# A change to a kernel

A Trainium2 kernel in Tile for eight cores. Each change is traced through the code before it is run; then its result is given, and at the end why.

## The inputs

From the reference program:

~~~python
D_MODEL = 1024
BATCH = 1
SEQ = 512
DEPTH = 1
N_HEADS_A = 8
HEAD_DIM = 64
WIDTH_A = N_HEADS_A * HEAD_DIM
KV_RANK = 128
IDX_HEADS = 8
IDX_DIM = 64
TOPK_MAX = 256
N_HEADS_B = 8
WIDTH_B = N_HEADS_B * HEAD_DIM
BLOCK_Q = 128
N_BUCKETS = 32
MAX_EXACT = N_BUCKETS // 2
MAX_DISTANCE = 128
ATTN_SCALE = HEAD_DIM ** -0.5
IDX_SCALE = (IDX_HEADS ** -0.5) * (IDX_DIM ** -0.5)
N_GROUPS = 4
EXPERTS_PER_GROUP = 8
N_EXPERTS = N_GROUPS * EXPERTS_PER_GROUP
D_EXPERT = 256
TOP_K_INNER = 2
PLE_DIM = 256
EPS = 1e-6
_COLS = [
    ("q_a", WIDTH_A),
    ("c_kv", KV_RANK),
    ("q_idx", IDX_HEADS * IDX_DIM),
    ("k_idx", IDX_DIM),
    ("w_idx", IDX_HEADS),
    ("qkv_b", 3 * WIDTH_B),
    ("gate_a", D_MODEL),
    ("gate_b", D_MODEL),
]
IN_COLS = sum(c for _, c in _COLS)
kernel_name = "hybrid_dsa_stickbreak_hmoe_block"
_drawn_inputs = setup_float32
def setup_float32(seed: int = 0) -> dict:
    key = jax.random.key(0)
    ks = jax.random.split(key, 24)
    f32 = jnp.float32
    def nrm(k, shape, fan_in):
        return jax.random.normal(k, shape, f32) * (fan_in ** -0.5)
    def gain(k, shape):
        return 1.0 + 0.05 * jax.random.normal(k, shape, f32)
    return {
        "x": jax.random.normal(ks[0], (BATCH, SEQ, D_MODEL), f32),
        "p": jax.random.normal(ks[1], (DEPTH, BATCH, SEQ, PLE_DIM), f32),
        "attn_norm": gain(ks[2], (DEPTH, D_MODEL)),
        "w_in": nrm(ks[3], (DEPTH, D_MODEL, IN_COLS), D_MODEL),
        "kv_norm": gain(ks[4], (DEPTH, KV_RANK)),
        "w_uk": nrm(ks[5], (DEPTH, N_HEADS_A, KV_RANK, HEAD_DIM), KV_RANK),
        "w_uv": nrm(ks[6], (DEPTH, N_HEADS_A, KV_RANK, HEAD_DIM), KV_RANK),
        "rel_bias": 0.5 * jax.random.normal(ks[7], (N_BUCKETS, N_HEADS_A), f32),
        "w_branch_a": nrm(ks[8], (DEPTH, WIDTH_A, D_MODEL), WIDTH_A),
        "w_branch_b": nrm(ks[9], (DEPTH, WIDTH_B, D_MODEL), WIDTH_B),
        "w_out": nrm(ks[10], (DEPTH, D_MODEL, D_MODEL), D_MODEL),
        "ffn_norm": gain(ks[11], (DEPTH, D_MODEL)),
        "w_r1": nrm(ks[12], (DEPTH, D_MODEL, N_GROUPS), D_MODEL),
        "b_r1": 0.01 * jax.random.normal(ks[13], (DEPTH, N_GROUPS), f32),
        "w_r2": nrm(ks[14], (DEPTH, N_GROUPS, D_MODEL, EXPERTS_PER_GROUP), D_MODEL),
        "b_r2": 0.01 * jax.random.normal(ks[15], (DEPTH, N_GROUPS, EXPERTS_PER_GROUP), f32),
        "w_gate": nrm(ks[16], (DEPTH, N_EXPERTS, D_MODEL, D_EXPERT), D_MODEL),
        "w_up": nrm(ks[17], (DEPTH, N_EXPERTS, D_MODEL, D_EXPERT), D_MODEL),
        "w_down": nrm(ks[18], (DEPTH, N_EXPERTS, D_EXPERT, D_MODEL), D_EXPERT),
        "ple_norm": gain(ks[19], (DEPTH, D_MODEL)),
        "w_ple_gate": nrm(ks[20], (DEPTH, D_MODEL, D_MODEL), D_MODEL),
        "w_ple": nrm(ks[21], (DEPTH, PLE_DIM, D_MODEL), PLE_DIM),
        "final_norm": gain(ks[22], (D_MODEL,)),
    }
def setup_float32(seed=0):
    import zlib
    import numpy as np
    out = dict(_drawn_inputs(seed))
    spreads = {}
    factors = {'kv_norm': 3.131, 'b_r1': 8.0, 'b_r2': 6.96, 'ple_norm': 18.36}
    for name, (base, spread) in spreads.items():
        noise = np.random.default_rng([zlib.crc32(name.encode()), seed]).standard_normal(out[name].shape)
        drawn = base * np.exp(spread * noise) if base else spread * noise
        out[name] = jnp.asarray(drawn.astype(out[name].dtype))
    for name, factor in factors.items():
        out[name] = (out[name] * factor).astype(out[name].dtype)
    return out
def setup_inputs():
    return {k: jnp.asarray(v).astype(jnp.bfloat16) for k, v in setup_float32(0).items()}
~~~

## The kernel

This version passes the check below. Parts that the changes do not touch are left out, as marked.

~~~python
import math
import ml_dtypes
import numpy as np
import concourse.bass as bass
from concourse import mybir
from concourse.bass import AP
from concourse.kernels.custom_comms.mesh import tile_mesh_allgather_device as all_gather
from concourse.kernels.custom_comms.mesh import tile_mesh_alltoall_device as all_to_all
F32, BF, F16 = mybir.dt.float32, mybir.dt.bfloat16, mybir.dt.float16
ALU, ACTF, AX = mybir.AluOpType, mybir.ActivationFunctionType, mybir.AxisListType
CHIP = [list(range(8))]
EPS = 1e-6
BIG = 1e30
def D(name, ap):
    pass
def input_shard_spec():
    return {}
def _bucket(d):
    if d < 16:
        return max(d, 0)
    return min(31, 16 + int(math.log(d / 16) / math.log(8.0) * 16 + 1e-9))
SHARE = {}
# ... lines 23 to 30 left out
    def __init__(self):
        self.cols, self.at, self.n = [], {}, 0
    def add(self, name, a):
        full = np.zeros((128, a.shape[1]), np.float32)
        full[: a.shape[0]] = a
        self.at[name] = (self.n, a.shape[1])
        self.cols.append(full)
        self.n += a.shape[1]
    def array(self, dtype):
        return np.concatenate(self.cols, 1).astype(dtype)
def _tables():
# ... lines 42 to 54 left out
    cb.add("iota64", np.tile(np.arange(64) + 1, (128, 1)))
# ... lines 56 to 82 left out
    return ce, cb, cf, cm, neg0, oh
def kernel(tc, ins, outs):
    nc = tc.nc
    out = outs[0]
    pool = tc.sbuf_pool(name="sb", bufs=1)
    psum = tc.psum_pool(name="ps", bufs=1)
    with pool as sb, psum as pp, tc.manual_schedule():
        _body(tc, nc, ins, out, sb, pp)
def _body(tc, nc, ins, out, sb, pp):
    V, S, G, T, SP = nc.vector, nc.scalar, nc.gpsimd, nc.tensor, nc.sync
    def st(name, shape, dt=BF):
        return sb.tile(shape, dt, name=name, tag=SHARE.get(name, name))
    def pt(bank, name, shape, dt=F32):
        return pp.tile(shape, dt, name=name, tag="bank%d" % bank)
    def mm(o, l, r, start=True, stop=True):
        T.matmul(o, lhsT=l, rhs=r, start=start, stop=stop)
    BFN = ml_dtypes.bfloat16
# ... lines 100 to 109 left out
    def B(name, p0=0, p1=128):
        pk, tile_ = (ce_, ce) if name in ce_.at else (cb_, cb)
        a, n = pk.at[name]
        return tile_[p0:p1, a : a + n]
    n1 = cf_.at["pair"][0]
    def C(name, p0=0, p1=128):
        a, n = cf_.at[name]
        return cf[p0:p1, a : a + n]
    zz = st("zz", [128, 512])
    V.memset(zz[:], 0.0)
    def warm(n, bank=7, cols=512):
        w = pt(bank, "warm", [128, 512])
        for _ in range(n):
            mm(w[:, 0:cols], zz[:, 0:128], zz[:, 0:cols])
    def zero(bank):
        mm(bank, zz[:, 0:128], zz[:, 0 : bank.shape[1]], True, False)
    def flat(ap):
        return ap.rearrange("p a b -> p (a b)")
    S.preload_act_table_set("natural_log_exp_and_others")
    x = ins["x"][0]
    xo = x.rearrange("(i c j) d -> c i j d", i=4, c=8)
    win = ins["w_in"][0].rearrange("(k p) n -> p k n", p=128)
    SP.dma_start(out=ce[:], in_=cet[:])
    gn = st("gn", [8, 2, 128])
    S.dma_start(out=gn[:, 0], in_=ins["attn_norm"][0].rearrange("(k p) -> k p", p=128))
    SP.dma_start(out=cf[:, 0:n1], in_=cft[:, 0:n1])
    widx = st("widx", [128, 8, 584])
    SP.dma_start(out=widx[:, :, 512:584], in_=win[:, :, 1152:1224])
    pid = SP.partition_id()
    pidS = S.partition_id()
    x2 = st("x2", [64, 1024])
    for i in range(4):
        e, pe = (SP, pid) if i % 2 == 0 else (S, pidS)
        e.dma_start(out=x2[16 * i : 16 * i + 16], in_=xo[bass.ds(pe, 1), i].rearrange("o j d -> (o j) d"))
    for q in range(4):
        SP.dma_start(out=widx[:, 2 * q : 2 * q + 2, 0:512], in_=win[:, 2 * q : 2 * q + 2, 640:1152])
    SP.dma_start(out=cf[:, n1:], in_=cft[:, n1:])
    rb = st("rb", [32, 8])
    SP.dma_start(out=rb[:], in_=ins["rel_bias"][:])
    SP.dma_start(out=gn[:, 1], in_=ins["ffn_norm"][0].rearrange("(k p) -> k p", p=128))
    cmask = st("cmask", [112, 256], F32)
    SP.dma_start(out=cmask[:], in_=cmt[bass.ds(pid * 112, 112)])
    oh = st("oh", [32, 272])
    SP.dma_start(out=oh[:], in_=oht[:, bass.ds(pid * -16 + 112, 272)])
    wqkv = st("wqkv", [128, 8, 3, 64])
    def load_qkv(s):
        SP.dma_start(out=wqkv[:, :, s], in_=win[:, :, bass.ds(pid * 64 + (1224 + 512 * s), 64)])
    load_qkv(0)
    def tick(dst):
        V.tensor_copy(out=dst, in_=zz[0:1, 0:1])
    def power(dst):
        a, _ = cf_.at["neghalf"]
        G.tensor_tensor(out=dst, in0=dst, in1=cf[0 : dst.shape[0], a : a + dst.shape[1]], op=ALU.pow)
    def rstd(dst, src, n):
        V.tensor_scalar(out=dst, in0=src, scalar1=1.0 / n, scalar2=EPS, op0=ALU.mult, op1=ALU.add)
        power(dst)
    rw = st("rw", [128, 3, 240], F32)
    G.memset(rw[:], 0.0)
    warm(10)
    gcol = st("gcol", [128, 2, 8], F32)
    pg = pt(0, "pg", [128, 8], BF)
    T.transpose(out=pg[:], in_=gn[:, 0], identity=B("ident", 0, 8)[:, 0:8])
    V.tensor_copy(out=gcol[:, 0], in_=pg[:])
    hg = st("hg", [128, 8, 64], F32)
    hl = st("hl", [128, 8, 2, 64])
    px = pt(1, "px", [128, 8, 64], BF)
    for k in range(8):
        T.transpose(out=px[:, k], in_=x2[:, 128 * k : 128 * k + 128], identity=B("ident", 0, 64)[:, 0:64])
    warm(3)
    ss2 = st("ss2", [64, 1], F32)
    junk = st("junk", [64, 1024])
    S.activation(out=junk[:], in_=x2[:], func=ACTF.Square, accum_out=ss2[:])
    for hf in range(2):
        ks = slice(4 * hf, 4 * hf + 4)
        V.tensor_tensor(out=hg[:, ks], in0=px[:, ks], in1=gcol[:, 0, ks].unsqueeze(2).to_broadcast([128, 4, 64]), op=ALU.mult)
    r2 = st("r2", [64, 1], F32)
    rstd(r2[:], ss2[:], 1024)
    for hf in range(2):
        ks = slice(4 * hf, 4 * hf + 4)
        S.copy(out=hl[:, ks, 0], in_=hg[:, ks])
        V.tensor_tensor(out=hl[:, ks, 1], in0=hg[:, ks], in1=hl[:, ks, 0], op=ALU.subtract)
    pk = pt(2, "pk", [128, 2, 64])
# ... lines 192 to 196 left out
    V.tensor_scalar(out=rdg[:], in0=C("ident32", 0, 64)[:, 0:64], scalar1=r2[:], scalar2=None, op0=ALU.mult)
    prb = pt(5, "prb", [128, 64])
    mm(prb[:], C("ones", 0, 64), rdg[:])
    rbc = st("rbc", [128, 64], F32)
    S.copy(out=rbc[:], in_=prb[:])
    ks2 = st("ks2", [128, 2, 64], F32)
    V.tensor_tensor(out=ks2[:], in0=pk[:], in1=rbc[:].unsqueeze(1).to_broadcast([128, 2, 64]), op=ALU.mult)
    kto = st("kto", [128, 64], F32)
    V.tensor_tensor(out=kto[:], in0=ks2[:, 0], in1=ks2[:, 1], op=ALU.add)
    kta = st("kta", [128, 8, 64], F32)
    all_gather(tc, kta[:], kto[:], "R p f -> S p R f", replica_groups=CHIP, stream="k")
    hh = st("hh", [128, 8, 64])
    V.tensor_tensor(out=hh[:], in0=hg[:], in1=rbc[:].unsqueeze(1).to_broadcast([128, 8, 64]), op=ALU.mult)
    hta = st("hta", [128, 8, 8, 64])
    all_gather(tc, hta[:], hh[:], "R p k f -> S p R k f", replica_groups=CHIP, stream="h")
    G.tensor_copy(out=wqkv[0:1, 0, 1, 0:1], in_=hh[0:1, 0, 0:1])
    load_qkv(1)
    load_qkv(2)
    wac = st("wac", [128, 8, 640])
    for q in range(4):
        SP.dma_start(out=wac[:, 2 * q : 2 * q + 2], in_=win[:, 2 * q : 2 * q + 2, 0:640])
    gkv = st("gkv", [64, 128])
    SP.dma_start(out=gkv[:], in_=ins["kv_norm"][0:1].to_broadcast([64, 128]))
    wg = st("wg", [128, 8, 256])
    SP.dma_start(out=wg[:], in_=win[:, :, bass.ds(pid * 256 + 2760, 256)])
    pb = pt(5, "pb", [8, 272])
    bs = st("bs", [8, 272])
    bd = nc.dram_tensor("bias_rows", [128, 288], BF)
    tb = st("tb", [128, 256])
    warm(2)
    pq = pt(4, "pq", [128, 4, 2, 64])
    zero(pq[:].rearrange("p m s t -> p (m s t)"))
    def project_q(k):
        for m in range(4):
            mm(pq[:, m], widx[:, k, 128 * m : 128 * m + 128], hl[:, k], False, k == 7 and m == 3)
    project_q(0)
    project_q(1)
    for k in range(2, 8):
        project_q(k)
    mm(pb[:], rb[:], oh[:])
    for k in range(8):
        mm(pw8[:], flat(hl[:, k]), widx[:, k, 576:584], k == 0, k == 7)
    qlo = st("qlo", [128, 4, 64], F32)
    S.copy(out=qlo[:], in_=pq[:, :, 1])
    S.copy(out=bs[:], in_=pb[:])
    SP.dma_start(out=AP(bd, 0, [[288, 8], [8 * 288 + 1, 16], [1, 272]]), in_=bs[:].unsqueeze(1).to_broadcast([8, 16, 272]))
    SP.dma_start(out=tb[:], in_=AP(bd, 16, [[288, 128], [1, 256]]))
    SP.dma_start(out=cb[:], in_=cbt[:])
    qt = st("qt", [128, 4, 4, 16], F32)
    V.tensor_tensor(
        out=qt[:].rearrange("p i m j -> p m i j"),
        in0=pq[:, :, 0].rearrange("p m (i j) -> p m i j", i=4),
        in1=qlo[:].rearrange("p m (i j) -> p m i j", i=4),
        op=ALU.add,
    )
    ktv = kta[:].rearrange("p r (i j) -> p i r j", i=4)
    psc = pt(6, "psc", [112, 256])
    mm(psc[:], C("ident32", 0, 112)[:, 0:112], cmask[:], True, False)
    segs = [(1, 0, 256), (2, 0, 256), (2, 1, 128), (3, 0, 256), (3, 1, 256)]
    rels = {}
    def relu_scores(i):
        w = 128 * (i + 1)
        pr = pt(3 - i, "pr", [128, w])
        for e in range(2):
            h = slice(64 * e, 64 * e + 64)
            mm(pr[h], flat(qt[h, i]), ktv[h, 0 : i + 1])
        rels[i] = st("rel%d" % i, [128, w], F32)
        S.activation(out=rels[i][:], in_=pr[:], func=ACTF.Relu)
    relu_scores(3)
    w8 = st("w8", [128, 8], F32)
    V.tensor_copy(out=w8[:], in_=pw8[:])
    aw = st("aw", [128, 2, 4, 16], F32)
    for e in range(2):
        V.tensor_tensor(
            out=aw[:, e],
            in0=w8[:].rearrange("p (m e) -> p e m", e=2)[:, e].unsqueeze(2).to_broadcast([128, 4, 16]),
            in1=C("jmask").unsqueeze(1).to_broadcast([128, 4, 16]),
            op=ALU.mult,
        )
# ... lines 276 to 279 left out
    V.tensor_copy(out=whj[:], in_=pw[:])
    for i in (3, 2, 1):
        V.tensor_scalar(out=rw[:, i - 1, 112:128], in0=C("jmask"), scalar1=whj[:, i : i + 1], scalar2=None, op0=ALU.mult)
    relu_scores(1)
    for i in (3, 2, 1):
        for _, seg, sw in [s for s in segs if s[0] == i]:
            o = 112 - (64 * seg + 16 * (i - 1))
            mm(psc[:, 0:sw], rw[:, i - 1, o : o + 112], rels[i][:, 256 * seg : 256 * seg + sw], False, i == 1)
    s0 = st("s0", [112, 256], F32)
    S.copy(out=s0[:], in_=psc[:])
    D("s0", s0[:])
    s1 = st("s1", [112, 256], F32)
    top = st("top", [112, 128], F32)
    def topk(a, b, hooks={}):
        for r in range(a, b):
            src = psc if r == 0 else s1
            V.max(out=top[:, 8 * r : 8 * r + 8], in_=src[:])
            if r < 15:
                V.match_replace(out=s1[:], in_to_replace=top[:, 8 * r : 8 * r + 8], in_values=src[:], imm_value=-3e38)
            for dst in hooks.get(r, ()):
                tick(dst)
    wuk = st("wuk", [128, 8, 64])
    wuv = st("wuv", [128, 8, 64])
    wbb = st("wbb", [64, 8, 1024])
    wba = st("wba", [128, 4, 1024])
    wout = st("wout", [128, 8, 1024])
    xr = st("xr", [128, 512])
    neg0 = st("neg0", [128, 128])
    r1n = st("r1n", [8, 128, 4])
    r2n = st("r2n", [32, 128, 8])
    brt = st("brt", [128, 36])
    brn = st("brn", [128, 32])
    gbc = st("gbc", [128, 3, 512])
    pown = st("pown", [64, 256])
    wbv = ins["w_branch_b"][0].rearrange("(h d) n -> d h n", d=64)
    wav = ins["w_branch_a"][0].rearrange("(m p) n -> p m n", p=128)
    wov = ins["w_out"][0].rearrange("(k p) n -> p k n", p=128)
    topk(0, 16, {
        4: [xr[0:1, 0:1]],
        5: [wuk[0:1, 0, 0:1]],
        7: [wuv[0:1, 0, 0:1]],
        8: [wbb[0:1, 0, 0:1]],
        10: [wbb[0:1, 4, 0:1]],
        11: [wba[0:1, 0, 0:1]],
        13: [wba[0:1, 2, 0:1]],
        14: [wout[0:1, 0, 0:1]],
    })
    for n in range(2):
        SP.dma_start(out=xr[64 * n : 64 * n + 64], in_=x2[:, 512 * n : 512 * n + 512])
    SP.dma_start(out=r1n[:], in_=ins["w_r1"][0].rearrange("(k p) g -> k p g", p=128))
    for g in range(4):
        SP.dma_start(out=r2n[8 * g : 8 * g + 8], in_=ins["w_r2"][0, g].rearrange("(k p) e -> k p e", p=128))
    SP.dma_start(out=wuk[:], in_=ins["w_uk"][0].rearrange("h c d -> c h d"))
    SP.dma_start(out=neg0[:], in_=ngt[bass.ds(pid * 128, 128)])
    SP.dma_start(out=brt[:, 0:4], in_=ins["b_r1"][0:1].to_broadcast([128, 4]))
    SP.dma_start(out=brn[:], in_=ins["b_r2"].rearrange("o g e -> o (g e)").to_broadcast([128, 32]))
    SP.dma_start(out=wuv[:], in_=ins["w_uv"][0].rearrange("h c d -> c h d"))
    for q in range(2):
        SP.dma_start(out=wbb[:, 4 * q : 4 * q + 4], in_=wbv[:, 4 * q : 4 * q + 4])
    for s, nm_ in enumerate(("ffn_norm", "ple_norm", "final_norm")):
        for n in range(2):
            v = ins[nm_][0:1] if nm_ != "final_norm" else ins[nm_][:].unsqueeze(0)
            SP.dma_start(out=gbc[64 * n : 64 * n + 64, s], in_=v[:, 512 * n : 512 * n + 512].to_broadcast([64, 512]))
    for q in range(2):
        SP.dma_start(out=wba[:, 2 * q : 2 * q + 2], in_=wav[:, 2 * q : 2 * q + 2])
    def load_out(q):
        SP.dma_start(out=wout[:, 2 * q : 2 * q + 2], in_=wov[:, 2 * q : 2 * q + 2])
    load_out(0)
    wgu = st("wgu", [128, 4, 8, 512])
    def load_gu(g, s):
        src = ins[("w_gate", "w_up")[s]][0].rearrange("(g c) (k p) f -> c g p k f", c=8, p=128)
        tick(wgu[0:1, g, 0, 256 * s : 256 * s + 1])
        SP.dma_start(out=wgu[:, g, :, 256 * s : 256 * s + 256], in_=src[bass.ds(pid, 1), g].rearrange("o p k f -> (o p) k f"))
    hn = hta[:].rearrange("p r k (i j) -> p k i r j", i=4)
    pqk = pt(0, "pqk", [128, 512])
    for k in range(8):
        mm(pqk[:], flat(wqkv[:, k, 0:2]), hn[:, k], k == 0, k == 7)
    pv = pt(1, "pv", [64, 512])
    def project_v(a, b):
        for k in range(a, b):
            mm(pv[:], wqkv[:, k, 2], hn[:, k], k == 0, k == 7)
    qb = st("qb", [64, 512])
    kb = st("kb", [64, 512])
    S.mul(out=qb[:], in_=pqk[0:64], mul=0.125)
    S.copy(out=kb[:], in_=pqk[64:128])
    project_v(0, 5)
    pz, azt, spt, at = {}, {}, {}, {}
    for j in (3, 2, 1, 0):
        pz[j] = pt((6, 4, 3, 2)[j], "z%d" % j, [128, 512 - 128 * j])
        mm(pz[j][:], kb[:, 128 * j : 128 * j + 128], qb[:, 128 * j : 512], True, True)
        azt[j] = st("az%d" % j, [128, 512 - 128 * j], F32)
        spt[j] = st("sp%d" % j, [128, 2, 512 - 128 * j])
    project_v(5, 8)
    pc = pt(7, "pc", [64, 128])
    for k in range(8):
        mm(pc[:], hh[:, k], wac[:, k, 512:640], k == 0, k == 7)
    pgas = [pt((0, 5)[s], "pga", [128, 8, 64]) for s in range(2)]
    def gate_columns(s):
        for k in range(8):
            mm(pgas[s][:], wg[:, k, 128 * s : 128 * s + 128], hta[:, :, k], k == 0, k == 7)
    gate_columns(0)
    def sp_abs(j):
        S.activation(out=azt[j][:], in_=pz[j][:], func=ACTF.Abs)
    def sp_relu(j):
        S.activation(out=spt[j][:, 0], in_=pz[j][:], func=ACTF.Relu)
    def sp_exp(j):
        S.activation(out=azt[j][:], in_=azt[j][:], func=ACTF.Exp, scale=-1.0)
    def sp_ln(j):
        S.activation(out=spt[j][:, 1], in_=azt[j][:], func=ACTF.Ln, bias=1.0)
        G.affine_select(
            out=spt[j][:, :, 0:128], in_=spt[j][:, :, 0:128], pattern=[[0, 2], [1, 128]], compare_op=ALU.is_gt, fill=0.0, base=0,
            channel_multiplier=-1,
        )
    def cum(j):
        for j2 in range(3, j - 1, -1):
            o = 128 * (j2 - j)
            for s in range(2):
                T.matmul(
                    pz[j][:, o:], lhsT=B("negtri") if j2 == j else B("negone"), rhs=spt[j2][:, s], start=False,
                    stop=j2 == j and s == 1, skip_group_check=True,
                )
    def sp_out(j):
        at[j] = st("a%d" % j, [128, 512 - 128 * j])
        S.activation(out=at[j][:], in_=pz[j][:], func=ACTF.Exp)
        G.affine_select(
            out=at[j][:, 0:128], in_=at[j][:, 0:128], pattern=[[1, 128]], compare_op=ALU.is_gt, fill=0.0, base=0, channel_multiplier=-1
        )
    ssc = st("ssc", [64, 1], F32)
# ... lines 408 to 410 left out
    cn = st("cn", [64, 128])
    cto = st("cto", [128, 64])
    cta = st("cta", [128, 8, 64])
    pct = pt(7, "pct", [128, 64], BF)
    sp_abs(3)
    sp_abs(2)
    sp_exp(3)
    sp_relu(3)
    S.activation(out=junk3[:], in_=pc[:], func=ACTF.Square, accum_out=ssc[:])
    sp_ln(3)
    G.tensor_scalar(out=rc[:], in0=ssc[:], scalar1=1.0 / 128, scalar2=EPS, op0=ALU.mult, op1=ALU.add)
    power(rc[:])
    sp_exp(2)
    sp_relu(2)
    sp_abs(1)
    S.activation(out=cn0[:], in_=pc[:], func=ACTF.Copy, scale=rc[:])
    G.tensor_tensor(out=cn[:], in0=cn0[:], in1=gkv[:], op=ALU.mult)
    sp_ln(2)
    vt = st("vt", [64, 512])
    S.copy(out=vt[:], in_=pv[:])
    T.transpose(out=pct[:], in_=cn[:], identity=B("ident", 0, 64)[:, 0:64])
    sp_exp(1)
    S.copy(out=cto[:], in_=pct[:])
    all_gather(tc, cta[:], cto[:], "R p f -> S p R f", replica_groups=CHIP, stream="h")
    sp_relu(1)
    sp_ln(1)
    gate_columns(1)
    pvt = pt(1, "pvt", [128, 4, 64], BF)
    for i in range(4):
        T.transpose(out=pvt[:, i], in_=vt[:, 128 * i : 128 * i + 128], identity=B("ident", 0, 64)[:, 0:64])
    sp_abs(0)
    sp_exp(0)
    sp_relu(0)
    cum(3)
    cum(2)
    cum(1)
    vb = st("vb", [128, 4, 64])
    S.copy(out=vb[:], in_=pvt[:])
    pqa = pt(1, "pqa", [128, 4, 64])
    for m in range(4):
        for k in range(8):
            mm(pqa[:, m], wac[:, k, 128 * m : 128 * m + 128], hh[:, k], k == 0, k == 7)
    sp_ln(0)
    puk = pt(7, "puk", [128, 4, 128], BF)
    for m in range(4):
        T.transpose(out=puk[:, m], in_=flat(wuk[:, 2 * m : 2 * m + 2]), identity=B("ident"))
    qat = st("qat", [128, 4, 64])
    S.copy(out=qat[:], in_=pqa[:])
    sp_out(3)
    sp_out(2)
    sp_out(1)
    ukt = st("ukt", [128, 4, 128])
    S.copy(out=ukt[:], in_=puk[:])
    cum(0)
    sp_out(0)
    ct = st("ct", [128, 4, 8, 16])
    G.tensor_copy(out=ct[:], in_=cta[:].rearrange("p r (i j) -> p i r j", i=4))
    qab = st("qab", [128, 4, 16, 8])
    for e in range(2):
        pab = pt((2, 3)[e], "pab", [128, 4, 64])
        for m in range(4):
            mm(pab[:, m], ukt[64 * e : 64 * e + 64, m], qat[64 * e : 64 * e + 64, m])
        S.mul(
            out=qab[:].rearrange("p i j (m e) -> p e i m j", e=2)[:, e],
            in_=pab[:].rearrange("p m (i j) -> p i m j", i=4),
            mul=0.125,
        )
    po = pt(1, "po", [64, 512])
    for j in range(4):
        mm(po[:, 128 * j :], vb[:, j], at[j][:], j == 0, j == 3)
    obs = st("obs", [64, 8, 4, 16])
    S.copy(out=obs[:], in_=po[:].rearrange("p (i c j) -> p c i j", i=4, c=8))
    D("obs", obs[:])
    obx = st("obx", [64, 8, 64])
    all_to_all(tc, obx[:], obs[:].rearrange("p c i j -> p c (i j)"), replica_groups=CHIP, stream="k")
    pcn = pt(7, "pcn", [128, 4, 128], BF)
    for i in range(4):
        T.transpose(out=pcn[:, i], in_=flat(ct[:, i]), identity=B("ident"))
    cnat = st("cnat", [128, 4, 128])
    S.copy(out=cnat[:], in_=pcn[:])
    S.preload_act_table_set("exp_and_others")
    sgo = st("sgo", [128, 8, 2, 64], F16)
    for s in range(2):
        S.activation(out=sgo[:, :, s], in_=pgas[s][:], func=ACTF.Tanh, scale=0.5)
    sgx = st("sgx", [128, 16, 64], F16)
    all_to_all(
        tc, sgx[:].rearrange("p (r s) t -> p r (s t)", s=2), sgo[:].rearrange("p r s t -> p r (s t)"), replica_groups=CHIP, stream="h"
    )
    G.tensor_copy(out=brt[:, 4:36].rearrange("p (e g) -> p g e", g=4), in_=brn[:].rearrange("p (g e) -> p g e", g=4))
    pls = {}
    def logits(i):
        w = 128 * (i + 1)
        pl = pt((2, 3, 6, 4)[i], "pl%d" % i, [128, w])
        mm(pl[:], flat(qab[:, i]), ct[:, 0 : i + 1].rearrange("p i r j -> p (i r j)"), True, False)
        if i == 0:
            mm(pl[:], B("ident"), tb[:, 128:256], False, False)
            mm(pl[:], B("ident"), neg0[:], False, True)
        else:
            mm(pl[:, w - 256 : w], B("ident"), tb[:], False, False)
        pls[i] = pl
    def masked(i):
        mine = [s for s in segs if s[0] == i]
        for n, (_, seg, sw) in enumerate(mine):
            mm(pls[i][:, 256 * seg : 256 * seg + sw], B("rsel%d%d" % (i, seg), 0, 112), negm[:, 0:sw], False, n == len(mine) - 1)
    prs, sms, nms = {}, {}, {}
    def rowmax(i):
        nms[i] = st("nm%d" % i, [128, 1], F32)
        V.tensor_reduce(out=nms[i][:], in_=pls[i][:], axis=AX.X, op=ALU.max, negate=True)
    def expo(i):
        w = 128 * (i + 1)
        prs[i] = st("p%d" % i, [128, w])
        sms[i] = st("sm%d" % i, [128, 1], F32)
        S.activation(out=prs[i][:], in_=pls[i][:], func=ACTF.Exp, bias=nms[i][:], accum_out=sms[i][:])
    ot = st("ot", [128, 8, 4, 16])
    ptrs, pTs, pots = {}, {}, {}
    def norm(i):
        V.reciprocal(out=sms[i][:], in_=sms[i][:])
        V.tensor_scalar(out=prs[i][:], in0=prs[i][:], scalar1=sms[i][:], scalar2=None, op0=ALU.mult)
    def trans(i):
        ptrs[i] = pt((6, 4, 5, 0)[i], "ptr%d" % i, [128, i + 1, 128], BF)
        for b in range(i + 1):
            T.transpose(out=ptrs[i][:, b], in_=prs[i][:, 128 * b : 128 * b + 128], identity=B("ident"))
    def evict(i, copy):
        pTs[i] = st("pT%d" % i, [128, i + 1, 128])
        copy(out=pTs[i][:], in_=ptrs[i][:])
    def values(i, copy):
        pot = pt((5, 0, 3, 2)[i], "pot%d" % i, [128, 16, 8])
        for b in range(i + 1):
            mm(flat(pot[:]), cnat[:, b], pTs[i][:, b], b == 0, b == i)
        copy(out=ot[:, :, i], in_=pot[:].rearrange("p j h -> p h j"))
    for i in (0, 3, 2, 1):
        logits(i)
    mg = st("mg", [48, 128], F32)
    ta = top[64:112]
    rev = AP(ta.tensor, ta.offset + 127, [list(ta.ap[0]), [-1, 128]])
    V.tensor_tensor(out=mg[:], in0=top[0:48], in1=rev, op=ALU.max)
    thr = st("thr", [128, 1], F32)
    V.memset(thr[:], 0.0)
    V.tensor_reduce(out=thr[0:48], in_=mg[:], axis=AX.X, op=ALU.min)
    V.tensor_copy(out=thr[64:112], in_=thr[0:48])
    negm = st("negm", [112, 256])
    V.tensor_scalar(out=negm[:], in0=s0[:], scalar1=thr[0:112], scalar2=-BIG, op0=ALU.is_lt, op1=ALU.mult)
    D("negm", negm[:])
    tick(wout[0:1, 2, 0:1])
    load_out(1)
    rowmax(0)
    expo(0)
    for i in (3, 2, 1):
        masked(i)
        rowmax(i)
        expo(i)
    tick(wout[0:1, 4, 0:1])
    load_out(2)
    px1 = pt(7, "px1", [128, 512])
    pyb = pt(1, "pyb", [128, 8, 64])
    for r in range(8):
        for h in range(8):
            mm(pyb[:, r], wbb[:, h, 128 * r : 128 * r + 128], obx[:, h], h == 0, h == 7)
    for i in (3, 2, 1, 0):
        norm(i)
        trans(i)
    tick(wout[0:1, 6, 0:1])
    load_out(3)
    ybm = st("ybm", [128, 8, 64])
    evict(3, S.copy)
    evict(2, V.tensor_copy)
    evict(1, S.copy)
    evict(0, V.tensor_copy)
    load_gu(0, 0)
    V.scalar_tensor_tensor(out=ybm[:], in0=sgx[:, 8:16], scalar=1.0, in1=pyb[:], op0=ALU.add, op1=ALU.mult)
    for i in (3, 2, 1, 0):
        values(i, S.copy)
    pwr = pt(6, "pwr", [128, 37, 8], BF)
    pu = pt(4, "pu", [128, 4, 64])
    for h in range(8):
        e = h % 2
        mm(pu[64 * e : 64 * e + 64, h // 2], wuv[:, h], flat(ot[:, h]))
    T.transpose(out=pwr[:, 36], in_=gn[:, 1], identity=B("ident", 0, 8)[:, 0:8])
    for g in range(4):
        T.transpose(out=pwr[:, g], in_=r1n[:, :, g], identity=B("ident", 0, 8)[:, 0:8])
    for e in range(8):
        T.transpose(out=pwr[:, 4 + 4 * e : 8 + 4 * e], in_=r2n[:, :, e], identity=B("ident", 0, 32)[:, 0:32])
    oat = st("oat", [128, 4, 64])
    V.tensor_copy(out=oat[:], in_=pu[:])
    D("oat", oat[:])
    load_gu(0, 1)
    for r in range(8):
        for n in range(2):
            mm(px1[64 * n : 64 * n + 64], ybm[:, r], wout[:, r, 512 * n : 512 * n + 512], r == 0, False)
    yam = st("yam", [128, 8, 64])
    pyas = []
    for hf in range(2):
        pya = pt((2, 3)[hf], "pya", [128, 4, 64])
        for r in range(4):
            for m in range(4):
                q = 4 * hf + r
                mm(pya[:, r], wba[:, m, 128 * q : 128 * q + 128], oat[:, m], m == 0, m == 3)
        hs = slice(4 * hf, 4 * hf + 4)
        V.scalar_tensor_tensor(out=yam[:, hs], in0=sgx[:, hs], scalar=1.0, in1=pya[:], op0=ALU.add, op1=ALU.mult)
    D("yam", yam[:])
    load_gu(1, 0)
    S.copy(out=gcol[:, 1], in_=pwr[:, 36])
    wrg = st("wrg", [128, 8, 36], F32)
    V.tensor_tensor(
        out=wrg[:].rearrange("p k c -> p c k"), in0=pwr[:, 0:36], in1=gcol[:, 1].unsqueeze(1).to_broadcast([128, 36, 8]), op=ALU.mult
    )
    for r in range(8):
        for n in range(2):
            mm(px1[64 * n : 64 * n + 64], yam[:, r], wout[:, r, 512 * n : 512 * n + 512], False, r == 7)
    wd = st("wd", [128, 4, 2, 1024])
    wple = st("wple", [128, 2, 1024])
    wpg = st("wpg", [128, 8, 1024])
    wdv = ins["w_down"][0].rearrange("(g c) (k p) f -> c g p k f", c=8, p=128)
    wpv = ins["w_ple_gate"][0].rearrange("(k p) n -> p k n", p=128)
    po_ = ins["p"][0, 0].rearrange("(i c j) d -> c i j d", i=4, c=8)
    for i in range(4):
        SP.dma_start(out=pown[16 * i : 16 * i + 16], in_=po_[bass.ds(pid, 1), i].rearrange("o j d -> (o j) d"))
    x1 = st("x1", [128, 512], F32)
    V.scalar_tensor_tensor(out=x1[:], in0=px1[:], scalar=0.5, in1=xr[:], op0=ALU.mult, op1=ALU.add)
    D("x1", x1[:])
    load_gu(1, 1)
    junk4 = st("junk4", [128, 512])
    def row_rstd(name, src):
        ss = st(name + "_ss", [128, 1], F32)
        S.activation(out=junk4[:], in_=src, func=ACTF.Square, accum_out=ss[:])
        pss = pt(1, "pss", [128, 1])
        mm(pss[:], C("pair"), ss[:])
        r = st(name + "_r", [128, 1], F32)
        rstd(r[:], pss[:], 1024)
        return r
    ptx = pt(0, "ptx", [128, 4, 128])
    for m in range(4):
        T.transpose(out=ptx[:, m], in_=x1[:, 128 * m : 128 * m + 128], identity=C("ident32"))
    xT = st("xT", [128, 4, 2, 64], F32)
    V.tensor_copy(out=xT[:].rearrange("p m n t -> p m (n t)"), in_=ptx[:])
    r1 = row_rstd("r1", x1[:])
    h2 = st("h2", [128, 512])
    V.scalar_tensor_tensor(out=h2[:], in0=x1[:], scalar=r1[:], in1=gbc[:, 0], op0=ALU.mult, op1=ALU.mult)
    h2a = st("h2a", [128, 8, 512])
    all_gather(tc, h2a[:], h2[:], "R p f -> S p R f", replica_groups=CHIP, stream="h")
    plg = pt(2, "plg", [128, 36])
    for k in range(8):
        for dup in range(2):
            mm(plg[64 * dup : 64 * dup + 64], xT[:, k % 4, k // 4], wrg[:, k], k == 0, k == 7)
    lg = st("lg", [128, 36], F32)
    V.scalar_tensor_tensor(out=lg[:], in0=plg[:], scalar=r1[:], in1=brt[:], op0=ALU.mult, op1=ALU.add)
    D("lg", lg[:])
    ngm = st("ngm", [128, 1], F32)
    V.tensor_reduce(out=ngm[:], in_=lg[:, 0:4], axis=AX.X, op=ALU.max, negate=True)
    gsel = st("gsel", [128, 4], F32)
    V.tensor_scalar(out=gsel[:], in0=lg[:, 0:4], scalar1=ngm[:], scalar2=0.0, op0=ALU.add, op1=ALU.is_lt)
    ge = st("ge", [128, 4], F32)
    gs = st("gs", [128, 1], F32)
    S.activation(out=ge[:], in_=lg[:, 0:4], func=ACTF.Exp, bias=ngm[:], accum_out=gs[:])
    em = st("em", [128, 4, 8], F32)
    V.scalar_tensor_tensor(
        out=em[:], in0=gsel[:].unsqueeze(2).to_broadcast([128, 4, 8]), scalar=-BIG, in1=lg[:, 4:36].rearrange("p (e g) -> p g e", g=4),
        op0=ALU.mult, op1=ALU.add,
    )
    emf = flat(em[:])
    t8 = st("t8", [128, 8], F32)
    V.max(out=t8[:], in_=emf)
    nb = st("nb", [128, 1], F32)
    V.tensor_scalar(out=nb[:], in0=t8[:, 0:1], scalar1=t8[:, 1:2], scalar2=-0.5, op0=ALU.add, op1=ALU.mult)
    ew = st("ew", [128, 32], F32)
    S.activation(out=ew[:], in_=emf, func=ACTF.Tanh, bias=nb[:])
    V.reciprocal(out=gs[:], in_=gs[:])
    tm = st("tm", [128, 32], F32)
    V.tensor_scalar(out=tm[:], in0=emf, scalar1=t8[:, 1:2], scalar2=gs[:], op0=ALU.is_ge, op1=ALU.mult)
# ... lines 680 to 685 left out
    ca = st("ca", [128, 8, 4], F32)
    all_to_all(tc, ca[:], cm[:], replica_groups=CHIP, stream="k")
    pto = pt(3, "pto", [128, 2, 64], BF)
    for k in range(2):
        T.transpose(out=pto[:, k], in_=pown[:, 128 * k : 128 * k + 128], identity=B("ident", 0, 64)[:, 0:64])
    pot_ = st("pot_", [128, 2, 64])
    S.copy(out=pot_[:], in_=pto[:])
    warm(9)
    msk = st("msk", [128, 8, 4])
    V.tensor_scalar(out=msk[:], in0=ca[:], scalar1=0.0, scalar2=None, op0=ALU.is_gt)
# ... lines 696 to 698 left out
    for g in range(4):
        SP.dma_start(out=wd[:, g], in_=wdv[bass.ds(pid, 1), g].rearrange("o p k f -> (o p) k f"))
    SP.dma_start(out=wple[:], in_=ins["w_ple"][0].rearrange("(k p) n -> p k n", p=128))
    for q in range(4):
        SP.dma_start(out=wpg[:, 2 * q : 2 * q + 2], in_=wpv[:, 2 * q : 2 * q + 2])
# ... lines 704 to 707 left out
    slot = st("slot", [128, 2, 8, 2])
# ... lines 709 to 713 left out
    sels = [st("sel%d" % p, [128, 8, 2, 64]) for p in range(2)]
    def onehot(p, r0, r1_):
        n = 2 * (r1_ - r0)
        V.tensor_tensor(
            out=sels[p][:, r0:r1_].rearrange("p r g s -> p (r g) s"),
            in0=B("iota64").unsqueeze(1).to_broadcast([128, n, 64]),
            in1=slot[:, p, r0:r1_].rearrange("p r g -> p (r g)").unsqueeze(2).to_broadcast([128, n, 64]),
            op=ALU.is_equal,
        )
# ... lines 723 to 726 left out
        V.tensor_reduce(out=ctot[:], in_=ca[:], axis=AX.X, op=ALU.add)
# ... lines 728 to 741 left out
        S.copy(out=xg[:, 0], in_=pgx[0][:])
        V.tensor_copy(out=xg[:, 1], in_=pgx[1][:])
# ... lines 744 to 750 left out
        V.tensor_scalar(out=cw[:], in0=pcw[:], scalar1=0.25, scalar2=None, op0=ALU.mult)
# ... lines 752 to 755 left out
        S.activation(out=selT[:], in_=pst[:], func=ACTF.Copy, scale=cw[:])
# ... lines 757 to 769 left out
        S.activation(out=th[:], in_=pgu[:, :, 0:2], func=ACTF.Tanh, scale=0.5)
        V.scalar_tensor_tensor(out=th[:], in0=th[:], scalar=1.0, in1=pgu[:, :, 0:2], op0=ALU.add, op1=ALU.mult)
        hid = st("hid%d" % p, [128, 2, 2, 64])
        V.tensor_tensor(out=hid[:], in0=th[:], in1=pgu[:, :, 2:4], op=ALU.mult)
        return hid
    def down(p, hid):
        oe = st("oe%d" % p, [128, 1024])
        for n in range(2):
            pdn = pt((0, 1, 3, 4)[2 * p + n], "pdn", [128, 512])
            for f in range(2):
                for e in range(2):
                    mm(pdn[64 * e : 64 * e + 64], hid[:, e, f], wd[:, 2 * p + e, f, 512 * n : 512 * n + 512], f == 0, f == 1)
            (S.copy if n else V.tensor_copy)(out=oe[:, 512 * n : 512 * n + 512], in_=pdn[:])
        oes.append(oe)
# ... lines 784 to 807 left out
        all_to_all(tc, yr, ym, replica_groups=CHIP, stream="hk"[q])
# ... lines 809 to 814 left out
    S.mul(out=ple[:], in_=ppl[:], mul=0.5)
# ... lines 816 to 823 left out
    def gather_y(q):
        cs = slice(256 * q, 256 * q + 256)
        for r in range(8):
            mm(px2[:, cs], B("ident"), yrs[q][:, r], r == 0, r == 7)
        V.tensor_tensor(out=xm[:, cs], in0=px2[:, cs], in1=x1[:, cs], op=ALU.add)
        S.activation(out=junk4[:, cs], in_=xm[:, cs], func=ACTF.Square, accum_out=ssq[:, q : q + 1])
        V.tensor_tensor(out=x3g[:, cs], in0=xm[:, cs], in1=gbc[:, 1, cs], op=ALU.mult)
    def turn(q):
        for m in range(2):
            T.transpose(out=p3s[q][:, m], in_=x3g[:, 256 * q + 128 * m : 256 * q + 128 * m + 128], identity=B("ident"))
        V.tensor_copy(out=h3[:, 2 * q : 2 * q + 2].rearrange("p m n t -> p m (n t)"), in_=p3s[q][:])
    def gate_y(q):
        for m in (2 * q, 2 * q + 1):
            for h in range(2):
                for n in range(2):
                    mm(
                        pgt[64 * n : 64 * n + 64], h3[:, m, h], wpg[:, 4 * h + m, 512 * n : 512 * n + 512],
                        m == 0 and h == 0, m == 3 and h == 1,
                    )
    gather_y(0)
    G.tensor_tensor(out=xp[:, 0:256], in0=xm[:, 0:256], in1=ple[:, 0:256], op=ALU.add)
# ... lines 845 to 851 left out
    V.tensor_scalar(out=r3[:], in0=pss3[:], scalar1=4.0 / 1024, scalar2=4 * EPS, op0=ALU.mult, op1=ALU.add)
# ... lines 853 to 855 left out
    G.tensor_tensor(out=xp[:, 256:], in0=xm[:, 256:], in1=ple[:, 256:], op=ALU.add)
# ... lines 857 to 861 left out
        S.activation(out=sg3[:, cs], in_=pgt[:, cs], func=ACTF.Tanh, scale=r3[:])
    for q in range(2):
        cs = slice(256 * q, 256 * q + 256)
        V.tensor_tensor(out=x3[:, cs], in0=sg3[:, cs], in1=ple[:, cs], op=ALU.mult)
        V.tensor_tensor(out=x3[:, cs], in0=x3[:, cs], in1=xp[:, cs], op=ALU.add)
        S.activation(out=junk4[:, cs], in_=x3[:, cs], func=ACTF.Square, accum_out=ss4[:, q : q + 1])
# ... lines 868 to 871 left out
    V.tensor_scalar(out=r4[:], in0=pss4[:], scalar1=1.0 / 1024, scalar2=EPS, op0=ALU.mult, op1=ALU.add)
    power(r4[:])
    V.tensor_tensor(out=x3[:], in0=x3[:], in1=gbc[:, 2], op=ALU.mult)
# ... lines 875 to 890 left out
~~~

## The check

Each version is built for the chip and then run in the instruction-level simulator with its race detector on. The run must end, and the outputs must be finite and agree with the reference within bounds. A version can fail by a data race, a semaphore race, a deadlock, NaN or inf, wrong values, a read of memory that it has not written, or a refusal by the build. The simulator fills memory that was never written with NaN and refuses most reads of bytes that still belong to an earlier tile. Tile gives a tile its slot at its first write; tiles of one tag take their slots in the order in which the code first writes them, while other ready work may be reordered; a deadlock over slots is found when the kernel is built.

## Change 1, to the kernel above

~~~diff
--- before.py
+++ after.py
@@ -209,16 +209,6 @@
     V.tensor_tensor(out=hh[:], in0=hg[:], in1=rbc[:].unsqueeze(1).to_broadcast([128, 8, 64]), op=ALU.mult)
     hta = st("hta", [128, 8, 8, 64])
     all_gather(tc, hta[:], hh[:], "R p k f -> S p R k f", replica_groups=CHIP, stream="h")
-    G.tensor_copy(out=wqkv[0:1, 0, 1, 0:1], in_=hh[0:1, 0, 0:1])
-    load_qkv(1)
-    load_qkv(2)
-    wac = st("wac", [128, 8, 640])
-    for q in range(4):
-        SP.dma_start(out=wac[:, 2 * q : 2 * q + 2], in_=win[:, 2 * q : 2 * q + 2, 0:640])
-    gkv = st("gkv", [64, 128])
-    SP.dma_start(out=gkv[:], in_=ins["kv_norm"][0:1].to_broadcast([64, 128]))
-    wg = st("wg", [128, 8, 256])
-    SP.dma_start(out=wg[:], in_=win[:, :, bass.ds(pid * 256 + 2760, 256)])
     pb = pt(5, "pb", [8, 272])
     bs = st("bs", [8, 272])
     bd = nc.dram_tensor("bias_rows", [128, 288], BF)
@@ -240,8 +230,18 @@
     S.copy(out=qlo[:], in_=pq[:, :, 1])
     S.copy(out=bs[:], in_=pb[:])
     SP.dma_start(out=AP(bd, 0, [[288, 8], [8 * 288 + 1, 16], [1, 272]]), in_=bs[:].unsqueeze(1).to_broadcast([8, 16, 272]))
+    G.tensor_copy(out=wqkv[0:1, 0, 1, 0:1], in_=hh[0:1, 0, 0:1])
+    load_qkv(1)
+    load_qkv(2)
+    wac = st("wac", [128, 8, 640])
+    for q in range(4):
+        SP.dma_start(out=wac[:, 2 * q : 2 * q + 2], in_=win[:, 2 * q : 2 * q + 2, 0:640])
+    wg = st("wg", [128, 8, 256])
+    SP.dma_start(out=wg[:], in_=win[:, :, bass.ds(pid * 256 + 2760, 256)])
     SP.dma_start(out=tb[:], in_=AP(bd, 16, [[288, 128], [1, 256]]))
     SP.dma_start(out=cb[:], in_=cbt[:])
+    gkv = st("gkv", [64, 128])
+    SP.dma_start(out=gkv[:], in_=ins["kv_norm"][0:1].to_broadcast([64, 128]))
     qt = st("qt", [128, 4, 4, 16], F32)
     V.tensor_tensor(
         out=qt[:].rearrange("p i m j -> p m i j"),
@@ -314,15 +314,16 @@
     wbv = ins["w_branch_b"][0].rearrange("(h d) n -> d h n", d=64)
     wav = ins["w_branch_a"][0].rearrange("(m p) n -> p m n", p=128)
     wov = ins["w_out"][0].rearrange("(k p) n -> p k n", p=128)
+    thr = st("thr", [128, 1], F32)
+    V.memset(thr[:], 0.0)
     topk(0, 16, {
-        4: [xr[0:1, 0:1]],
-        5: [wuk[0:1, 0, 0:1]],
-        7: [wuv[0:1, 0, 0:1]],
-        8: [wbb[0:1, 0, 0:1]],
-        10: [wbb[0:1, 4, 0:1]],
-        11: [wba[0:1, 0, 0:1]],
-        13: [wba[0:1, 2, 0:1]],
-        14: [wout[0:1, 0, 0:1]],
+        2: [xr[0:1, 0:1], wuk[0:1, 0, 0:1]],
+        3: [wuv[0:1, 0, 0:1]],
+        4: [wbb[0:1, 0, 0:1]],
+        5: [wbb[0:1, 4, 0:1]],
+        9: [wout[0:1, 0, 0:1]],
+        11: [wout[0:1, 2, 0:1]],
+        13: [wout[0:1, 4, 0:1]],
     })
     for n in range(2):
         SP.dma_start(out=xr[64 * n : 64 * n + 64], in_=x2[:, 512 * n : 512 * n + 512])
@@ -336,15 +337,13 @@
     SP.dma_start(out=wuv[:], in_=ins["w_uv"][0].rearrange("h c d -> c h d"))
     for q in range(2):
         SP.dma_start(out=wbb[:, 4 * q : 4 * q + 4], in_=wbv[:, 4 * q : 4 * q + 4])
-    for s, nm_ in enumerate(("ffn_norm", "ple_norm", "final_norm")):
-        for n in range(2):
-            v = ins[nm_][0:1] if nm_ != "final_norm" else ins[nm_][:].unsqueeze(0)
-            SP.dma_start(out=gbc[64 * n : 64 * n + 64, s], in_=v[:, 512 * n : 512 * n + 512].to_broadcast([64, 512]))
-    for q in range(2):
-        SP.dma_start(out=wba[:, 2 * q : 2 * q + 2], in_=wav[:, 2 * q : 2 * q + 2])
     def load_out(q):
         SP.dma_start(out=wout[:, 2 * q : 2 * q + 2], in_=wov[:, 2 * q : 2 * q + 2])
-    load_out(0)
+    for q in range(3):
+        load_out(q)
+    def load_branch_a(q):
+        tick(wba[0:1, 2 * q, 0:1])
+        SP.dma_start(out=wba[:, 2 * q : 2 * q + 2], in_=wav[:, 2 * q : 2 * q + 2])
     wgu = st("wgu", [128, 4, 8, 512])
     def load_gu(g, s):
         src = ins[("w_gate", "w_up")[s]][0].rearrange("(g c) (k p) f -> c g p k f", c=8, p=128)
@@ -369,10 +368,10 @@
         mm(pz[j][:], kb[:, 128 * j : 128 * j + 128], qb[:, 128 * j : 512], True, True)
         azt[j] = st("az%d" % j, [128, 512 - 128 * j], F32)
         spt[j] = st("sp%d" % j, [128, 2, 512 - 128 * j])
-    project_v(5, 8)
     pc = pt(7, "pc", [64, 128])
     for k in range(8):
         mm(pc[:], hh[:, k], wac[:, k, 512:640], k == 0, k == 7)
+    project_v(5, 8)
     pgas = [pt((0, 5)[s], "pga", [128, 8, 64]) for s in range(2)]
     def gate_columns(s):
         for k in range(8):
@@ -417,86 +416,72 @@
     sp_exp(3)
     sp_relu(3)
     S.activation(out=junk3[:], in_=pc[:], func=ACTF.Square, accum_out=ssc[:])
-    sp_ln(3)
     G.tensor_scalar(out=rc[:], in0=ssc[:], scalar1=1.0 / 128, scalar2=EPS, op0=ALU.mult, op1=ALU.add)
     power(rc[:])
+    sp_ln(3)
     sp_exp(2)
     sp_relu(2)
-    sp_abs(1)
     S.activation(out=cn0[:], in_=pc[:], func=ACTF.Copy, scale=rc[:])
     G.tensor_tensor(out=cn[:], in0=cn0[:], in1=gkv[:], op=ALU.mult)
     sp_ln(2)
     vt = st("vt", [64, 512])
     S.copy(out=vt[:], in_=pv[:])
+    pqa = pt(5, "pqa", [128, 4, 64])
+    for m in range(4):
+        for k in range(8):
+            mm(pqa[:, m], wac[:, k, 128 * m : 128 * m + 128], hh[:, k], k == 0, k == 7)
+    sp_abs(1)
+    sp_exp(1)
     T.transpose(out=pct[:], in_=cn[:], identity=B("ident", 0, 64)[:, 0:64])
-    sp_exp(1)
     S.copy(out=cto[:], in_=pct[:])
     all_gather(tc, cta[:], cto[:], "R p f -> S p R f", replica_groups=CHIP, stream="h")
+    qat = st("qat", [128, 4, 64])
+    S.copy(out=qat[:], in_=pqa[:])
     sp_relu(1)
     sp_ln(1)
-    gate_columns(1)
+    puk = pt(7, "puk", [128, 4, 128], BF)
+    for m in range(4):
+        T.transpose(out=puk[:, m], in_=flat(wuk[:, 2 * m : 2 * m + 2]), identity=B("ident"))
     pvt = pt(1, "pvt", [128, 4, 64], BF)
     for i in range(4):
         T.transpose(out=pvt[:, i], in_=vt[:, 128 * i : 128 * i + 128], identity=B("ident", 0, 64)[:, 0:64])
+    cum(3)
+    gate_columns(1)
+    ukt = st("ukt", [128, 4, 128])
+    S.copy(out=ukt[:], in_=puk[:])
     sp_abs(0)
     sp_exp(0)
+    ct = st("ct", [128, 4, 8, 16])
+    G.tensor_copy(out=ct[:], in_=cta[:].rearrange("p r (i j) -> p i r j", i=4))
     sp_relu(0)
-    cum(3)
+    sp_ln(0)
     cum(2)
     cum(1)
     vb = st("vb", [128, 4, 64])
     S.copy(out=vb[:], in_=pvt[:])
-    pqa = pt(1, "pqa", [128, 4, 64])
-    for m in range(4):
-        for k in range(8):
-            mm(pqa[:, m], wac[:, k, 128 * m : 128 * m + 128], hh[:, k], k == 0, k == 7)
-    sp_ln(0)
-    puk = pt(7, "puk", [128, 4, 128], BF)
-    for m in range(4):
-        T.transpose(out=puk[:, m], in_=flat(wuk[:, 2 * m : 2 * m + 2]), identity=B("ident"))
-    qat = st("qat", [128, 4, 64])
-    S.copy(out=qat[:], in_=pqa[:])
     sp_out(3)
     sp_out(2)
     sp_out(1)
-    ukt = st("ukt", [128, 4, 128])
-    S.copy(out=ukt[:], in_=puk[:])
-    cum(0)
-    sp_out(0)
-    ct = st("ct", [128, 4, 8, 16])
-    G.tensor_copy(out=ct[:], in_=cta[:].rearrange("p r (i j) -> p i r j", i=4))
-    qab = st("qab", [128, 4, 16, 8])
-    for e in range(2):
-        pab = pt((2, 3)[e], "pab", [128, 4, 64])
-        for m in range(4):
-            mm(pab[:, m], ukt[64 * e : 64 * e + 64, m], qat[64 * e : 64 * e + 64, m])
-        S.mul(
-            out=qab[:].rearrange("p i j (m e) -> p e i m j", e=2)[:, e],
-            in_=pab[:].rearrange("p m (i j) -> p i m j", i=4),
-            mul=0.125,
-        )
-    po = pt(1, "po", [64, 512])
-    for j in range(4):
-        mm(po[:, 128 * j :], vb[:, j], at[j][:], j == 0, j == 3)
-    obs = st("obs", [64, 8, 4, 16])
-    S.copy(out=obs[:], in_=po[:].rearrange("p (i c j) -> p c i j", i=4, c=8))
-    D("obs", obs[:])
-    obx = st("obx", [64, 8, 64])
-    all_to_all(tc, obx[:], obs[:].rearrange("p c i j -> p c (i j)"), replica_groups=CHIP, stream="k")
     pcn = pt(7, "pcn", [128, 4, 128], BF)
     for i in range(4):
         T.transpose(out=pcn[:, i], in_=flat(ct[:, i]), identity=B("ident"))
+    qab = st("qab", [128, 4, 16, 8])
+    pabs = []
+    for e in range(2):
+        pab = pt((6, 4)[e], "pab", [128, 4, 64])
+        for m in range(4):
+            mm(pab[:, m], ukt[64 * e : 64 * e + 64, m], qat[64 * e : 64 * e + 64, m])
+        pabs.append(pab)
+    cum(0)
+    for e in range(2):
+        S.mul(
+            out=qab[:].rearrange("p i j (m e) -> p e i m j", e=2)[:, e],
+            in_=pabs[e][:].rearrange("p m (i j) -> p i m j", i=4),
+            mul=0.125,
+        )
+    sp_out(0)
     cnat = st("cnat", [128, 4, 128])
     S.copy(out=cnat[:], in_=pcn[:])
-    S.preload_act_table_set("exp_and_others")
-    sgo = st("sgo", [128, 8, 2, 64], F16)
-    for s in range(2):
-        S.activation(out=sgo[:, :, s], in_=pgas[s][:], func=ACTF.Tanh, scale=0.5)
-    sgx = st("sgx", [128, 16, 64], F16)
-    all_to_all(
-        tc, sgx[:].rearrange("p (r s) t -> p r (s t)", s=2), sgo[:].rearrange("p r s t -> p r (s t)"), replica_groups=CHIP, stream="h"
-    )
-    G.tensor_copy(out=brt[:, 4:36].rearrange("p (e g) -> p g e", g=4), in_=brn[:].rearrange("p (g e) -> p g e", g=4))
     pls = {}
     def logits(i):
         w = 128 * (i + 1)
@@ -538,29 +523,47 @@
         for b in range(i + 1):
             mm(flat(pot[:]), cnat[:, b], pTs[i][:, b], b == 0, b == i)
         copy(out=ot[:, :, i], in_=pot[:].rearrange("p j h -> p h j"))
-    for i in (0, 3, 2, 1):
+    for i in (3, 2, 1):
         logits(i)
+    po = pt(1, "po", [64, 512])
+    for j in range(4):
+        mm(po[:, 128 * j :], vb[:, j], at[j][:], j == 0, j == 3)
+    obs = st("obs", [64, 8, 4, 16])
+    S.copy(out=obs[:], in_=po[:].rearrange("p (i c j) -> p c i j", i=4, c=8))
+    D("obs", obs[:])
+    obx = st("obx", [64, 8, 64])
+    all_to_all(tc, obx[:], obs[:].rearrange("p c i j -> p c (i j)"), replica_groups=CHIP, stream="k")
+    logits(0)
+    S.preload_act_table_set("exp_and_others")
+    sgo = st("sgo", [128, 8, 2, 64], F16)
+    for s in range(2):
+        S.activation(out=sgo[:, :, s], in_=pgas[s][:], func=ACTF.Tanh, scale=0.5)
+    sgx = st("sgx", [128, 16, 64], F16)
+    all_to_all(
+        tc, sgx[:].rearrange("p (r s) t -> p r (s t)", s=2), sgo[:].rearrange("p r s t -> p r (s t)"), replica_groups=CHIP, stream="h"
+    )
+    G.tensor_copy(out=brt[:, 4:36].rearrange("p (e g) -> p g e", g=4), in_=brn[:].rearrange("p (g e) -> p g e", g=4))
     mg = st("mg", [48, 128], F32)
     ta = top[64:112]
     rev = AP(ta.tensor, ta.offset + 127, [list(ta.ap[0]), [-1, 128]])
     V.tensor_tensor(out=mg[:], in0=top[0:48], in1=rev, op=ALU.max)
-    thr = st("thr", [128, 1], F32)
-    V.memset(thr[:], 0.0)
     V.tensor_reduce(out=thr[0:48], in_=mg[:], axis=AX.X, op=ALU.min)
     V.tensor_copy(out=thr[64:112], in_=thr[0:48])
     negm = st("negm", [112, 256])
     V.tensor_scalar(out=negm[:], in0=s0[:], scalar1=thr[0:112], scalar2=-BIG, op0=ALU.is_lt, op1=ALU.mult)
     D("negm", negm[:])
-    tick(wout[0:1, 2, 0:1])
-    load_out(1)
-    rowmax(0)
-    expo(0)
     for i in (3, 2, 1):
         masked(i)
         rowmax(i)
         expo(i)
-    tick(wout[0:1, 4, 0:1])
-    load_out(2)
+        if i == 3:
+            tick(wout[0:1, 6, 0:1])
+            load_out(3)
+        if i == 2:
+            load_branch_a(0)
+    rowmax(0)
+    expo(0)
+    load_branch_a(1)
     px1 = pt(7, "px1", [128, 512])
     pyb = pt(1, "pyb", [128, 8, 64])
     for r in range(8):
@@ -569,17 +572,30 @@
     for i in (3, 2, 1, 0):
         norm(i)
         trans(i)
-    tick(wout[0:1, 6, 0:1])
-    load_out(3)
+    for s, nm_ in enumerate(("ffn_norm", "ple_norm", "final_norm")):
+        for n in range(2):
+            v = ins[nm_][0:1] if nm_ != "final_norm" else ins[nm_][:].unsqueeze(0)
+            SP.dma_start(out=gbc[64 * n : 64 * n + 64, s], in_=v[:, 512 * n : 512 * n + 512].to_broadcast([64, 512]))
     ybm = st("ybm", [128, 8, 64])
+    def branch_b(hf):
+        hs = slice(4 * hf, 4 * hf + 4)
+        V.scalar_tensor_tensor(out=ybm[:, hs], in0=sgx[:, 8 + 4 * hf : 12 + 4 * hf], scalar=1.0, in1=pyb[:, hs], op0=ALU.add, op1=ALU.mult)
+    def merge(src, r0, r1_, first, last):
+        for r in range(r0, r1_):
+            for n in range(2):
+                mm(px1[64 * n : 64 * n + 64], src[:, r], wout[:, r, 512 * n : 512 * n + 512], first and r == 0, last and r == 7)
     evict(3, S.copy)
     evict(2, V.tensor_copy)
     evict(1, S.copy)
     evict(0, V.tensor_copy)
+    branch_b(0)
+    branch_b(1)
     load_gu(0, 0)
-    V.scalar_tensor_tensor(out=ybm[:], in0=sgx[:, 8:16], scalar=1.0, in1=pyb[:], op0=ALU.add, op1=ALU.mult)
-    for i in (3, 2, 1, 0):
-        values(i, S.copy)
+    values(3, S.copy)
+    values(2, S.copy)
+    values(1, S.copy)
+    values(0, S.copy)
+    merge(ybm, 0, 8, True, False)
     pwr = pt(6, "pwr", [128, 37, 8], BF)
     pu = pt(4, "pu", [128, 4, 64])
     for h in range(8):
@@ -594,9 +610,6 @@
     V.tensor_copy(out=oat[:], in_=pu[:])
     D("oat", oat[:])
     load_gu(0, 1)
-    for r in range(8):
-        for n in range(2):
-            mm(px1[64 * n : 64 * n + 64], ybm[:, r], wout[:, r, 512 * n : 512 * n + 512], r == 0, False)
     yam = st("yam", [128, 8, 64])
     pyas = []
     for hf in range(2):
@@ -614,9 +627,7 @@
     V.tensor_tensor(
         out=wrg[:].rearrange("p k c -> p c k"), in0=pwr[:, 0:36], in1=gcol[:, 1].unsqueeze(1).to_broadcast([128, 36, 8]), op=ALU.mult
     )
-    for r in range(8):
-        for n in range(2):
-            mm(px1[64 * n : 64 * n + 64], yam[:, r], wout[:, r, 512 * n : 512 * n + 512], False, r == 7)
+    merge(yam, 0, 8, False, True)
     wd = st("wd", [128, 4, 2, 1024])
     wple = st("wple", [128, 2, 1024])
     wpg = st("wpg", [128, 8, 1024])
~~~

### Trace

1. The hunks in order.
   - wqkv slices 1–2, wac, wg and gkv loads move below the `bd` store.
   - `thr` and its memset move above `topk`. The hooks are renumbered, with three wout ticks and no wba ticks. The gbc loads move later. `load_out(0..2)` are issued together, and `load_branch_a` ticks and loads wba halves.
   - `project_v(5, 8)` goes after the pc matmuls.
   - In the attention block, pqa moves from bank 1 to bank 5 and earlier; puk, ukt, ct and pcn move earlier. pab moves from banks (2, 3) to (6, 4), with its matmuls before `cum(0)` and its evictions after.
   - logits run 3, 2, 1, then po/obs/obx, then 0. The sgo exchange follows. `rowmax(0)` and `expo(0)` go after 3, 2, 1.
   - ybm is made in two halves, and `merge` replaces the two px1 loops.

2. Moved loads. The `G.tensor_copy` into `wqkv[0:1, 0, 1, 0:1]` still precedes `load_qkv(1)`. wqkv is first read by pqk, wac by pc, wg by `gate_columns(0)`, and gkv by the cn multiply; all are below the loads. The tb load still follows the `bd` store that writes the rows it reads, and the order is kept in the code. The place closes there.

3. `thr` is memset over 128 partitions, then rewritten at 0:48 and 64:112, and read as `thr[0:112]`. Partitions 48–63 hold the memset's 0.0, as before. SHARE is left out, so a tag shared by `thr` cannot be judged.

4. Are all wout and wba pieces loaded before use? wout rows 0–5 come from `for q in range(3)`, and rows 6–7 from `load_out(3)` at i == 3. The first reader is `merge(ybm, 0, 8, True, False)`, which is later. wba halves 0 and 1 come at i == 2 and after `expo(0)`; pya reads them later. gbc has six loads, all before h2. Every byte has a writer under its own name.

5. Bank 5: pgas[1] is created by tile() before pqa, but its slot is taken at its first write, in `gate_columns(1)`. pqa is written first and read by `S.copy(out=qat[:], in_=pqa[:])`, which stands before `gate_columns(1)`. Later, ptr2 follows sgo, the reader of pgas[1]. Bank 5 has a clean succession.

6. Bank 7: pc is last read by the cn0 activation, then pct by cto, puk by ukt, and pcn by cnat, then px1. Each reader stands before the next tile's first matmul. Bank 1: pv is read by vt, pvt by vb, then po by obs, then pyb. Both close on these reads.

7. Banks 2 and 3: z3 and z2 are read for the last time in `sp_out(3)` and `sp_out(2)`. The next writers are pl0 and pl1 in `logits`. That is clean.

8. Banks 6 and 4. The z map is `pt((6, 4, 3, 2)[j], "z%d" % j, ...)`, so j = 0 gives bank 6, j = 1 bank 4, j = 2 bank 3 and j = 3 bank 2. The new pab map is `pt((6, 4)[e], "pab", ...)`, so e = 0 takes tag "bank6" and e = 1 takes "bank4". The pool has bufs=1, one slot per tag. For e = 1, z1 is last written in `cum(1)` and last read in `sp_out(1)`, both above the pab matmuls, so bank 4 is free in time.

9. For e = 0, is z0 finished? The order in the new code is `sp_out(1)`, the pcn transposes, `mm(pab[:, m], ...)` for e = 0 and e = 1, `cum(0)`, the two `S.mul` evictions, and `sp_out(0)`. z0 is still to be written by `cum(0)`: eight matmuls, for j2 = 3, 2, 1, 0 and s = 0, 1, into `pz[0]`. Then `sp_out(0)` reads it through `S.activation(out=at[j][:], in_=pz[j][:], func=ACTF.Exp)`. So the first write of pab e = 0 needs the only bank 6 slot while z0 has accesses left.

10. Followed to the end on the engines: the first pab matmul waits for z0's release. The release depends on all of z0's accessors, the `cum(0)` matmuls and `sp_out(0)` included. `cum(0)` stands behind pab on TensorE. The Trainium skill's TensorE page says that matmuls start and complete in program order; only LDWEIGHTS is pulled ahead. On ScalarE, `sp_out(0)` also stands behind the e = 0 and e = 1 `S.mul` instructions, which read pab. ScalarE is strict FIFO by the skill's PSUM page. So there are two cycles: pab → release of z0 → `cum(0)` → behind pab, and `S.mul` → pab → release → `sp_out(0)` → behind `S.mul`.

11. Could a reorder open it? `cum(0)` does not depend on pab by data, so a scheduler free to issue it ahead of the blocked pab matmul, and `sp_out(0)` ahead of the muls, would get through. The body runs under `tc.manual_schedule()`, whose name says that the written order stands. How strictly it does so is not printed. This leaves some chance of a pass.

12. The old code had no such knot: pab used banks 2 and 3 after `sp_out(3)` and `sp_out(2)`, and bank 6 was next taken by pl2 after `sp_out(0)`.

13. Remaining places. `logits(0)` sits after po and still writes pl0 before `rowmax(0)`. `branch_b(0)` and `branch_b(1)` read sgx rows 8–11 and 12–15, which together are the old 8:16. `merge` starts px1 at r == 0 of ybm and stops at r == 7 of yam, as the two old loops did. `project_v(5, 8)` only changes place, and pv is read later by vt. The early `cum(3)` needs only spt3 and negtri, both written above it.

14. The one fault found is in bank 6, where pab e = 0 claims the slot while z0 still awaits `cum(0)` and `sp_out(0)`. In the written order this is a circular wait over a slot, met when the kernel is built and before any value is produced. The forecast is a deadlock, with a small reserve for a scheduler that issues `cum(0)` first.

Verdict before the run: it deadlocks (chance of passing: 13 in 100).

### Result

The version deadlocked.

~~~text
concourse.bass_interp.DeadlockException: Deadlock detected!
Tile pab_592 (needed by I-593, InstMatmult from kernel.py::98) is waiting for a slot of tag 'bank6' of pool 'ps' (bufs=1); all of that tag's slots are held by z0_437.
If the tiles on a line above must be live at the same time, raise bufs= for their tag or give some of them another tag.
Core 0, ins I-594, InstMatmult from kernel.py::98 deadlocked waiting for instruction I-593, InstMatmult from kernel.py::98 to start in instruction I-594
Core 0, ins I-595, InstMatmult from kernel.py::98 deadlocked waiting for instruction I-594, InstMatmult from kernel.py::98 to start in instruction I-595
~~~

## Trying a fix

Steps 9 and 10 found this fault. `pab_592` is pab for e = 0, I-593 its first matmul, and `z0_437` the holder of 'bank6' at bufs=1. The repair needs a free bank: z3 leaves bank 2 at `sp_out(3)`, and `logits(0)` takes it last.

~~~diff
--- before.py
+++ after.py
@@ -469,5 +469,5 @@
     pabs = []
     for e in range(2):
-        pab = pt((6, 4)[e], "pab", [128, 4, 64])
+        pab = pt((2, 4)[e], "pab", [128, 4, 64])
         for m in range(4):
             mm(pab[:, m], ukt[64 * e : 64 * e + 64, m], qat[64 * e : 64 * e + 64, m])
~~~

z3's last reader, `sp_out(3)`, precedes pab, and both `S.mul` evictions precede pl3 in bank 4 and pl0 in bank 2. Bank 6 then passes from z0 to pl2 after `sp_out(0)`. The two pab tiles stay in separate banks, and no space is added. The later bank successions also close in the written order. The remaining risk is a second fault behind the left-out SHARE tags, since several SBUF tiles are now first written earlier or later. Chance of passing: 85 in 100.

The patched version passed the check.

The run confirms that bank 2 for e = 0 removes the wait; the patched version was not run on a chip. The patch cures the fault, keeps pab above `cum(0)` and adds only the slot waits of bank 2, which the written order already meets: pab for e = 0 waits for `sp_out(3)`, and pl0 waits for the `S.mul` of e = 0. In the first cause "`logits(0)` takes it last" is false for bank 2 as a whole: `pt((5, 0, 3, 2)[i]` gives that bank to pot3 later. The left-out SHARE entries caused no failure.

## Why change 1 failed

The rule is that a tag's only slot under `bufs=1` passes on after its holder's last access, so every access of the holder has to be able to run before the next tile's first write. `bufs=1` is in the code, and the release after the last access is how Tile frees a tile. Before the change, `pab` stood below `sp_out(3)` and `sp_out(2)`, the last readers of the tiles in its two banks.

On a chip. The build stops while the instructions are being ordered, so no program exists and nothing reaches a chip.

The trace in hindsight. Steps 8 to 10 decided it.

Step 13 is false in "needs only spt3 and negtri": `cum(3)` accumulates with `start=False` into z3, so it also needs z3's first matmul and the reads `sp_abs(3)` and `sp_relu(3)`, all written above it.

Step 11 rested on the name of `tc.manual_schedule()`. The result settles that doubt: z0 still held the slot, so `cum(0)` and `sp_out(0)` were not both issued past the waiting instructions. I-594 and I-595 come from line 98, the matmul inside `mm`, which `cum` does not use, so they are not the matmuls of `cum(0)`. Step 3 is inexact in "SHARE is left out": the line `SHARE = {}` is printed, and only lines 23 to 30 after it, which may fill it, are not. The tag of `thr` therefore stays unknown, but the patched version passed with `thr` in its new place. No second fault showed.

To carry over. When a tile is moved to another tag or above other instructions in a one-slot-per-tag pool, list every later write and read of the tile holding that tag, and check that none stands behind the new tile's first write or its readers in engine order, or waits for them through data.
